# A change to a kernel

A Trainium2 kernel in raw Bass. Each change is traced through the code before it is run; then its result is given, and at the end why.

## The inputs

From the reference program:

~~~python
D_MODEL = 1024
BATCH = 1
SEQ = 1024
DEPTH = 1
MIX_WIDTH = D_MODEL
RET_WIDTH = MIX_WIDTH // 2
RET_HEADS = 4
RET_HEAD_DIM = RET_WIDTH // RET_HEADS
SB_WIDTH = MIX_WIDTH - RET_WIDTH
SB_HEADS = 8
SB_HEAD_DIM = SB_WIDTH // SB_HEADS
IN_PROJ_WIDTH = 4 * RET_WIDTH + 3 * SB_WIDTH
RET_CHUNK = 128
SB_BLOCK = 128
ROPE_BASE = 10000.0
N_EXPERTS = 32
TOP_K = 4
D_FF = D_MODEL
SWIGLU_LIMIT = 7.0
SWIGLU_ALPHA = 1.702
MOE_BLOCK = 128
EPS = 1e-6
kernel_name = "hymba_retention_stickbreaking_moe"
_drawn_inputs = setup_inputs
def setup_inputs(seed: int = 0) -> dict:
    key = jax.random.key(seed)
    ks = jax.random.split(key, 16)
    f32 = jnp.float32
    nrm = lambda k, shape, scale: jax.random.normal(k, shape, f32) * scale
    return {
        "x": nrm(ks[0], (BATCH, SEQ, D_MODEL), 1.0),
        "attn_norm_g": 1.0 + nrm(ks[1], (DEPTH, D_MODEL), 0.02),
        "w_in": nrm(ks[2], (DEPTH, D_MODEL, IN_PROJ_WIDTH), D_MODEL ** -0.5),
        "ret_norm_g": 1.0 + nrm(ks[3], (DEPTH, RET_HEADS, RET_HEAD_DIM), 0.02),
        "sb_q_norm_g": 1.0 + nrm(ks[4], (DEPTH, SB_HEAD_DIM), 0.02),
        "sb_k_norm_g": 1.0 + nrm(ks[5], (DEPTH, SB_HEAD_DIM), 0.02),
        "w_out": nrm(ks[6], (DEPTH, MIX_WIDTH, D_MODEL), MIX_WIDTH ** -0.5),
        "ffn_norm_g": 1.0 + nrm(ks[7], (DEPTH, D_MODEL), 0.02),
        "w_router": nrm(ks[8], (DEPTH, D_MODEL, N_EXPERTS), D_MODEL ** -0.5),
        "b_router": nrm(ks[9], (DEPTH, N_EXPERTS), 0.01),
        "w_gate_up": nrm(ks[10], (DEPTH, N_EXPERTS, D_MODEL, 2 * D_FF), D_MODEL ** -0.5),
        "b_gate_up": nrm(ks[11], (DEPTH, N_EXPERTS, 2 * D_FF), 0.02),
        "w_down": nrm(ks[12], (DEPTH, N_EXPERTS, D_FF, D_MODEL), D_FF ** -0.5),
        "b_down": nrm(ks[13], (DEPTH, N_EXPERTS, D_MODEL), 0.02),
    }
def setup_inputs(seed=0):
    import zlib
    import numpy as np
    out = dict(_drawn_inputs(seed))
    spreads = {}
    factors = {'sb_q_norm_g': 3.553,
     'sb_k_norm_g': 3.606,
     'b_gate_up': 5.857,
     'b_down': 6.631,
     'ret_norm_g': 3.289,
     'b_router': 3.039}
    for name, (base, spread) in spreads.items():
        noise = np.random.default_rng([zlib.crc32(name.encode()), seed]).standard_normal(out[name].shape)
        drawn = base * np.exp(spread * noise) if base else spread * noise
        out[name] = __import__('jax').numpy.asarray(drawn.astype(out[name].dtype))
    for name, factor in factors.items():
        out[name] = (out[name] * factor).astype(out[name].dtype)
    return out
~~~

## The kernel

This version passes the check below. Parts that the changes do not touch are left out, as marked.

~~~python
from contextlib import ExitStack
import numpy as np
import concourse.bass as bass
from concourse import mybir
F32 = mybir.dt.float32
U32 = mybir.dt.uint32
I32 = mybir.dt.int32
BF16 = mybir.dt.bfloat16
F32R = mybir.dt.float32r
ALU = mybir.AluOpType
ACT = mybir.ActivationFunctionType
X = mybir.AxisListType.X
P = 128
S = 1024
D = 1024
NT = S // P
KD = D // P
RH = 4
SH = 8
HD = 64
NIN = 3584
CH = 512
SL = 256
HT = NT // 2
NE = 32
OV = 32
GR = P // OV
RO = 2
CAP = 168
SLOTS = P + RO * OV
NH = 1 + RO
TOPK = 4
NB1 = -(-S // CAP) - 1
NX = TOPK * S // CAP + 1
# ... lines 35 to 40 stand in the diff
C_ID, C_ON, C_MB, C_BO, C_LS, C_CA = (P * i for i in range(6))
C_IO = 6 * P
C_I32 = C_IO + NH * P
C_TID = C_I32 + NE
C_TIL = C_TID + NT
C_GV = C_TIL + NT
C_GO = C_GV + NT * RH
C_TH = C_GO + NT * RH
C_IX = C_TH + NB1
C_SEL = C_IX + NX
C_J = C_SEL + NE + 1
C_KEEP = C_J + 1
C_N = C_KEEP + NH
# ... lines 54 to 84 left out
def layer(nc, x, attn_norm_g, w_in, ret_norm_g, sb_q_norm_g, sb_k_norm_g, w_out, ffn_norm_g,
          w_router, b_router, w_gate_up, b_gate_up, w_down, b_down, consts, rope, out):
    with ExitStack() as ctx:
# ... lines 88 to 91 left out
        def sem(name):
            return ctx.enter_context(nc.semaphore(name))
# ... lines 94 to 98 left out
        mix = sb("mix", [P, 8192])
        work = sb("work", [P, 9728])
        cst = sb("cst", [P, C_N])
        small = sb("small", [P, 1154])
        bank = [ctx.enter_context(nc.psum_tensor(f"bank{i}", [P, 512], F32)) for i in range(8)]
        xn_dram = nc.dram_tensor("xn_scratch", [S, D], F32, kind="Internal").ap()
        ident = cst[:, C_ID:C_ID + P]
        no_key = cst[:, C_MB:C_MB + P]
        block_ones = cst[:, C_BO:C_BO + P]
        before = cst[:, C_LS:C_LS + P]
        ones = cst[:, C_ON:C_ON + P]
        causal = cst[:, C_CA:C_CA + P]
        slot_at = cst[:, C_IO:C_IO + NH * P]
        expert_rows = cst[0:3 * NE, C_SEL:C_SEL + NE + 1]
        quarter = cst[:, C_J:C_J + 1]
        in_block = cst[:, C_KEEP:C_KEEP + NH]
        iota_e = cst[:, C_I32:C_I32 + NE]
        tok_id = cst[:, C_TID:C_TID + NT]
        tile_at = cst[:, C_TIL:C_TIL + NT]
        g_v = cst[:, C_GV:C_GV + NT * RH].rearrange("p (i h) -> p i h", h=RH)
        further = cst[:, C_TH:C_TH + NB1]
        iota_x = cst[:, C_IX:C_IX + NX]
        g_o = cst[:, C_GO:C_GO + NT * RH].rearrange("p (i h) -> p i h", h=RH)
        def region(t, at, *shape):
            n = int(np.prod(shape))
            v = t[:, at:at + n]
            if len(shape) == 1:
                return v
            names = "abcd"[:len(shape)]
            return v.rearrange(f"p ({' '.join(names)}) -> p {' '.join(names)}",
                               **{k: s for k, s in zip(names, shape)})
# ... lines 130 to 165 left out
        x2 = region(work, 2048, 2, D)
        xn2 = region(work, 4096, 2, D)
# ... lines 168 to 176 left out
        brt = small[:, 192:224]
        eps = small[:, 888:889]
        logits = region(small, 224, NT, NE)
# ... lines 180 to 183 left out
        f_m = region(small[:, 898:1026].bitcast(BF16), 0, NT, NE)
        before_b = small[:, 1026:1090].bitcast(BF16)
        ones_b = small[:, 1090:1154].bitcast(BF16)
        ssq2, ms2, rstd2 = small[:, 864:872], small[:, 872:880], small[:, 880:888]
# ... lines 188 to 248 left out
        e_x2 = sem("e_x2")
# ... lines 250 to 252 left out
        e_inv = sem("e_inv")
        e_norm = sem("e_norm")
        e_st = [sem(f"e_st{i}") for i in range(2)]
        e_tr = sem("e_tr")
        e_xf = sem("e_xf")
        e_log = sem("e_log")
        e_logb = sem("e_logb")
        b_ok = sem("b_ok")
        f_step = sem("f_step")
        f_exp = sem("f_exp")
        f_rank = sem("f_rank")
        it_step = sem("it_step")
        l_wrap = sem("l_wrap")
        l_pos = sem("l_pos")
# ... lines 267 to 269 left out
        bias_ok = sem("bias_ok")
        gu_in = [sem(f"gu_in{c}") for c in range(4)]
        dn_in = [sem(f"dn_in{c}") for c in range(2)]
        l_hot = sem("l_hot")
        l_id = sem("l_id")
        l_sum = sem("l_sum")
        l_keep = sem("l_keep")
        l_ok = sem("l_ok")
        g_in = sem("g_in")
# ... lines 279 to 282 left out
        m_gate = sem("m_gate")
        m_up = sem("m_up")
        m_sig = sem("m_sig")
        m_gs = sem("m_gs")
# ... lines 287 to 292 stand in the diff
        c_lo = sem("c_lo")
        b_cast = sem("b_cast")
        b_sub = sem("b_sub")
        m_yo = sem("m_yo")
# ... lines 297 to 353 left out
        hid = region(hx, 0, KD, SLOTS)
# ... lines 355 to 365 left out
        pos = region(hx, 6784, NT, NE + 1)
        twx = region(hx[:, 7048:7048 + NT * (NE + 1) * 3 // 2].bitcast(BF16), 0, NT, NE + 1, 3)
        tw_s = region(hx[:, 7444:7444 + NT * 5 // 2].bitcast(BF16), 0, NT, 5)
        pos_s = region(hx, 7464, NT)
        pos_t = region(small, 840, NT)
        it_base = region(hx, 7472, NI)
        it_low = region(hx, 7472 + NI, NI)
        it_f = region(hx, 7472 + 2 * NI, 2, NI)
        it_i = region(hx, 7472 + 4 * NI, 2, NI).bitcast(I32)
        btab = region(small, 224, NE, 16)
        be = region(small, 736, 16)
        l_raw = region(small, 752, NH)
        idx = small[:, 756:756 + NH].bitcast(U32)
        wsel = small[:, 760:760 + NH]
        idx_sc = small[:, 764:764 + NH].bitcast(U32)
        w_sc = small[:, 768:768 + NH]
# ... lines 382 to 401 stand in the diff
        gu_ring = region(ring, 0, KD, 2048)
        dn_ring = region(ring, 16384, KD, D)
        xr = x[0].rearrange("(i p) d -> i p d", p=P)
        outr = out[0].rearrange("(i p) d -> i p d", p=P)
        out_rows = out[0]
        out_quarters = out[0].rearrange("t (j n) -> (t j) n", j=GR)
        xn_quarters = xn_dram.rearrange("t (j n) -> (t j) n", j=GR)
# ... lines 409 to 414 left out
        def _(sp_eng):
# ... lines 416 to 453 left out
            for i in range(NT):
                e.wait_ge(e_x2, 2 * i + 2)
                e.dma_start(outr[i], x2[:, i % 2]).then_inc(e_st[i % 2], 16)
                e.wait_ge(e_norm, i + 1)
# ... lines 458 to 463 stand in the diff
                    e.wait_ge(m_gu, n * 8 + (2 * c - 6))
                    e.dma_start(gu_ring[:, :, c * 512:(c + 1) * 512], gu_r[x_e, c]).then_inc(gu_in[c], 16)
                for c in range(2):
                    e.wait_ge(m_dn, n * 2 + 2)
                    e.dma_start(dn_ring[:, :, c * 512:(c + 1) * 512], dn_r[x_e, c]).then_inc(dn_in[c], 16)
            with e.Fori(1, NE) as n:
                load_expert(n, n)
            e.wait_ge(it_step, IT_STEPS)
            more = e.value_load(it_i[0:1, 1, NI - 1:NI], min_val=0, max_val=NX - 1)
            with e.If(more > 0):
                with e.Fori(NE, more + NE) as n:
                    load_expert(n, e.value_load(it_i[0:1, 0, bass.ds(n, 1)], min_val=0, max_val=NE - 1))
        @block.gpsimd
        def _(e):
            e.dma_start(brt, b_router.to_broadcast([P, NE])).then_inc(rt_in, 16)
            e.dma_start(wr, w_router[0].rearrange("(k p) n -> p k n", p=P)).then_inc(rt_in, 16)
            for th in range(2):
                for q in range(2 * RH):
                    dst = (rqT if q < RH else rkT)[:, q % RH, :]
                    e.wait_ge(prj_free, NG // 2 * th + q + 1)
                    e.tensor_tensor(dst, dst, prj_tmp[:, q % 2], ALU.add).then_inc(rope_ok, 1)
                for c in range(HT * th, HT * (th + 1)):
# ... lines 486 to 488 left out
                    e.tensor_tensor(ob, ob, rs.unsqueeze(2).to_broadcast([P, RH, P]), ALU.mult).then_inc(r_norm, 1)
            e.wait_ge(r_mix, NT)
            e.wait_ge(prj_free, NG)
            e.memset(dv[0:1, 0], 0.0).then_inc(z_zero, 1)
            e.wait_ge(z_zero, 1)
# ... lines 494 to 502 stand in the diff
            e.wait_ge(e_log, NT)
            e.wait_ge(e_st[0], 128)
# ... lines 505 to 515 stand in the diff
                e.sem_inc(pool_go, 1)
                e.indirect_dma_start(out=out_rows, in_=y_m, in_offset=None, compute_op=ALU.add,
                                     out_offset=bass.IndirectOffsetOnAxis(ap=idx_sc[:, 0:1], axis=0)).then_inc(sc_done, 16)
                for r in range(RO):
                    e.indirect_dma_start(out=out_quarters, in_=y_o[:, r], in_offset=None, compute_op=ALU.add,
                                         out_offset=bass.IndirectOffsetOnAxis(ap=idx_sc[:, 1 + r:2 + r], axis=0))\
                        .then_inc(sc_done, 16)
            def block_dmas(n):
# ... lines 524 to 530 stand in the diff
            e.wait_ge(sc_done, 48 * NE + 48)
            e.wait_ge(g_in, 48 * (NE + 1))
            e.wait_ge(it_step, IT_STEPS)
            more = e.value_load(it_i[0:1, 1, NI - 1:NI], min_val=0, max_val=NX - 1)
            with e.If(more > 0):
                with e.Fori(NE, more + NE) as n:
                    block_dmas(n)
                    e.wait_ge(sc_done, n * 48 + 96)
                    e.wait_ge(g_in, n * 48 + 96)
                    e.sem_inc(pool_go, 1)
        @block.scalar
        def _(e):
            e.dma_start(cst[:, :], consts).then_inc(const_in, 16)
# ... lines 544 to 658 left out
            for i in range(NT):
                e.wait_ge(e_x2, 2 * i + 2)
                if i + 2 < NT:
                    e.dma_start(x_re[:, i % 2], xr[i + 2]).then_inc(xr_in[i % 2], 16)
                if i:
                    e.wait_ge(e_sq, i)
                e.activation(e_dump, x2[:, i % 2], ACT.Square, accum_out=ssq2[:, i:i + 1]).then_inc(e_sq, 1)
                e.wait_ge(e_ms, i + 1)
# ... lines 667 to 673 stand in the diff
            e.activation(f_w, f_w, ACT.Exp).then_inc(f_exp, 1)
            e.wait_ge(e_log, NT)
            e.wait_ge(e_st[0], 128)
# ... lines 677 to 682 stand in the diff
                for h in range(g, 3):
                    rows = slice(h * NE, (h + 1) * NE)
                    cp = e.activation(bias_d[rows], b_raw[rows], ACT.Copy)
                cp.then_inc(b_cast, 1)
# ... lines 687 to 691 left out
            def weigh_rows(n):
# ... lines 693 to 697 left out
                for r in range(RO):
                    e.activation(y_o[:, r], bank[7][:, r * 2 * P:(r + 1) * 2 * P], ACT.Copy,
                                 scale=w_sc[:, 1 + r:2 + r]).then_inc(m_yo, 1)
            def block_act(n):
                for f in range(KD):
# ... lines 703 to 707 left out
                    if 3 <= f < 7:
                        upper(n, f - 2)
                    e.wait_ge(m_hid, n * 8 + (f + 3))
                    e.activation(hid_hi[:, f], hid[:, f, 0:P], ACT.Copy).then_inc(h_hi, 1)
# ... lines 712 to 720 stand in the diff
                    block_act(n)
        @block.tensor
        def _(e):
            def turn_tile(i):
                e.wait_ge(a_norm, i + 1)
                for hf in range(2):
                    m = 2 * i + hf
                    if m >= 4:
                        e.wait_ge(a_hx, m - 3)
                    for q in range(4):
                        mm = e.transpose(bank[4 + m % 4][:, q * P:(q + 1) * P],
                                         x_norm[i % 2][:, (4 * hf + q) * P:(4 * hf + q + 1) * P], ident)
                    mm.then_inc(a_tr, 1)
# ... lines 734 to 736 left out
            e.transpose(bank[3][:, 0:V_N], vec_rows, cst[0:V_N, C_ID:C_ID + V_N]).then_inc(vec_tr, 1)
            def project(g):
# ... lines 739 to 743 left out
                for k in range(KD):
                    if g in (0, NG // 2) and k % 2 == 0:
                        e.wait_ge(xs_lo, 4 * u["th"] + k // 2 + 1)
                    for xs, ws in ((x_hi, w_hi), (x_lo, w_hi), (x_hi, w_lo)):
                        if u["c"] in T_CHUNKS:
                            dst, lhs, rhs = bank[g % 3][:, :], ws[b][:, k, u["s"] * P:(u["s"] + 1) * P], xs[:, k, :]
                        else:
                            dst, lhs, rhs = bank[g % 3][:, 0:SL], xs[:, k, u["s"] * P:(u["s"] + 1) * P], ws[b][:, k, :]
                        mm = e.matmul(dst, lhs, rhs, start=k == 0 and (xs is x_hi and ws is w_hi),
# ... lines 753 to 759 left out
            def retention(th, t):
                c = chunk_at(th, t - 2)
                if c is not None:
                    e.wait_ge(r_norm, c + 1)
                    e.wait_ge(r_k, HT * th + min(t, HT))
                    for h in range(RH):
                        mm = e.transpose(bank[4][:, h * P:(h + 1) * P], o_buf[:, c % 2, h * P:(h + 1) * P], ident)
                    mm.then_inc(r_tr, 1)
                c = chunk_at(th, t - 1)
                if c is not None:
# ... lines 770 to 775 left out
                    for h in range(RH):
                        o = bank[6][:, h * P:(h + 1) * P]
                        mm = e.matmul(o, s_msk[:, c % 2, h * P:(h + 1) * P], rv[:, i, h * P:(h + 1) * P],
                                      start=True, stop=c == 0)
                        if c:
                            mm = e.matmul(o, rqT[:, h, i * P:(i + 1) * P], state[:, h * P:(h + 1) * P],
                                          start=False, stop=True)
                    mm.then_inc(r_out, 1)
                    for h in range(RH):
                        mm = e.matmul(bank[7][:, h * P:(h + 1) * P], k_tok[:, c % 2, h * P:(h + 1) * P],
# ... lines 786 to 837 left out
            def turn_rest(n):
# ... lines 839 to 842 left out
                for t in range(u["n"]):
                    at = u["at"] + t * P
                    mm = e.transpose(bank[4 + n % 2][:, t * P:(t + 1) * P], rem[:, u["row"], at:at + P], ident)
                mm.then_inc(z_tr, 1)
            def values(n):
# ... lines 848 to 853 left out
                for t in range(u["n"]):
                    for m, pr in ((n, slice(0, HD)), (n + 1, slice(HD, P))):
                        h = units[m]["h"]
                        mm = e.matmul(out_bank(u)[pr, cols], dv[:, u["k0"] // P + t, h * HD:(h + 1) * HD],
# ... lines 858 to 875 left out
            def out_proj(i):
                for nh in range(2):
                    g = 2 * i + nh
                    if g >= 4:
                        e.wait_ge(e_x2, g - 3)
                    for k in range(KD):
                        if i == 0:
                            e.wait_ge(es_lo, 10 + k + 1 if nh else (2 if k == 0 else k + 3))
                        elif nh == 0 and k == 0:
                            e.wait_ge(es_lo, 18 + 2 * i)
                        tokens, cols = slice(i * P, (i + 1) * P), slice(nh * CH, (nh + 1) * CH)
                        e.matmul(bank[g % 4][:, :], mix_hi[:, k, tokens], wo_hi[:, k, cols], start=k == 0, stop=False)
                        e.matmul(bank[g % 4][:, :], mix_lo[:, k, tokens], wo_hi[:, k, cols], start=False, stop=False)
                        mm = e.matmul(bank[g % 4][:, :], mix_hi[:, k, tokens], wo_lo[:, k, cols], start=False,
# ... lines 890 to 902 stand in the diff
                if i:
                    e.wait_ge(e_logb, 6 * i - 5)
                for k in range(KD):
                    mm = e.matmul(bank[6][:, 0:NE], xfT[:, i % 2, k, :], wr[:, k, :], start=k == 0, stop=k == KD - 1)
                mm.then_inc(e_log, 1)
# ... lines 908 to 915 left out
            e.wait_ge(e_logb, 6 * NT)
            e.matmul(bank[2][:, 0:NT * NE], before_b, f_m.rearrange("p i e -> p (i e)"), start=True, stop=False,
                     skip_group_check=True)
            for j in range(NT - 1):
                n = NT - 1 - j
                mm = e.matmul(bank[2][:, (j + 1) * NE:NT * NE].rearrange("p (i e) -> p i e", e=NE), ones_b,
                              f_m[:, j:j + 1, :].to_broadcast([P, n, NE]), start=False, stop=j == NT - 2,
                              skip_group_check=True)
            for j in range(NT):
                mm = e.matmul(bank[3][:, 0:NE], ones_b, f_m[:, j, :], start=j == 0, stop=j == NT - 1)
            mm.then_inc(f_rank, 1)
            def token_list():
                for h in range(NH):
                    for i in range(NT):
                        mm = e.matmul(bank[7][:, 5 * h:5 * h + 5], hot[:, i, h * P:(h + 1) * P], tw_s[:, i, :],
                                      start=i == 0, stop=i == NT - 1)
                mm.then_inc(l_sum, 1)
            def turn_tokens():
                for m in range(2):
                    for q in range(4):
                        mm = e.transpose(bank[4 + m][:, q * P:(q + 1) * P], xg[:, (4 * m + q) * P:(4 * m + q + 1) * P], ident)
                    mm.then_inc(g_tr, 1)
                for r in range(RO):
# ... lines 939 to 953 stand in the diff
                return slice(j * OV, (j + 1) * OV)
            def down_bias(t):
                e.matmul(bank[2 + t][:, :], sel, bias_d[:, t * CH:(t + 1) * CH], start=True, stop=False,
                         skip_group_check=True)
            def over_bias():
                for r in range(RO):
                    for j in range(GR):
                        e.matmul(bank[7][quarter_rows(j), r * 2 * P:(r + 1) * 2 * P], sel[:, 0:OV],
                                 bias_d[:, j * 2 * P:(j + 1) * 2 * P], start=r == 0, stop=False, skip_group_check=True)
            def down_main(n, t, k):
# ... lines 964 to 967 left out
                for h, w in ((hid_hi, dn_hi), (hid_lo, dn_hi), (hid_hi, dn_lo)):
                    mm = e.matmul(bank[2 + t][:, :], h[:, k], w[:, t, k], start=False, stop=k == KD - 1 and w is dn_lo,
                                  skip_group_check=True)
                if k == KD - 1:
                    mm.then_inc(m_dn, 1)
# ... lines 973 to 978 left out
            def block_matmuls(n, w, tokens):
                e.wait_ge(g_xT, n * 4 + 4)
                for f in range(KD):
# ... lines 982 to 984 left out
                    for part in range(2):
                        for k in range(KD):
                            mm = e.matmul(bank[f % 2][:, part * CAP:part * CAP + w],
# ... lines 988 to 1001 left out
                e.wait_ge(g_in, n * 48 + 96)
# ... lines 1003 to 1005 left out
                e.wait_ge(l_ok, n + 2)
# ... lines 1007 to 1013 left out
            def block_pe(n):
                tokens = e.value_load(it_i[0:1, 1, bass.ds(n, 1)], min_val=-S, max_val=S)
                def choose(widths):
# ... lines 1017 to 1019 left out
                    half = len(widths) // 2
                    with e.If(tokens <= widths[half - 1]):
                        choose(widths[:half])
# ... lines 1023 to 1031 stand in the diff
                    block_pe(n)
        @block.vector
        def _(e):
            def normalise(i):
                e.wait_ge(a_sq, i + 1)
                e.tensor_scalar(ms[:, i:i + 1], ssq[:, i:i + 1], 1.0 / D, EPS, ALU.mult, ALU.add).then_inc(a_ms, 1)
# ... lines 1038 to 1042 left out
                e.tensor_scalar(x_norm[i % 2], x_in[i % HT], rstd[:, i:i + 1], None, ALU.mult).then_inc(a_norm, 1)
            def to_raw(i):
                if i >= HT:
                    e.wait_ge(xs_lo, KD // 2)
                for hf in range(2):
                    e.wait_ge(a_tr, 2 * i + hf + 1)
# ... lines 1049 to 1072 left out
            def qk_norm(q):
                u = groups[QK[q]]
                c, th = u["c"], u["th"]
                dst = (sqT if c == 4 else skT)[:, u["row"], th * CH:(th + 1) * CH]
# ... lines 1077 to 1079 left out
            def retention(th, t):
# ... lines 1081 to 1097 left out
                if c is not None:
                    e.wait_ge(r_tr, c + 1)
                    dst = mixT[:, 0:RH, c * P:(c + 1) * P]
# ... lines 1101 to 1167 left out
            def remaining(n):
# ... lines 1169 to 1180 left out
                e.tensor_tensor_scan(rem[:, u["row"], u["at"]:u["at"] + u["w"]][:, ::-1], stick[:, n % 4, 0:u["w"]][:, ::-1],
                                     least, left, ALU.mult, with_least).then_inc(z_rem, 1)
# ... lines 1183 to 1194 left out
                        pair_low(n // PAIR + 1, (n % PAIR - 9) // 4)
                if n >= 8 and units[n - 8]["ends"] and units[n - 8]["par"] == 1:
                    chain_out(n - 8)
            e.wait_ge(z_pv, NU)
# ... lines 1199 to 1204 stand in the diff
                    g = 2 * i + nh
                    e.wait_ge(e_prj, g + 1)
                    e.tensor_tensor(x2[:, i % 2, nh * CH:(nh + 1) * CH], bank[g % 4][:, :],
                                    x_re[:, i % 2, nh * CH:(nh + 1) * CH], ALU.add).then_inc(e_x2, 1)
                e.wait_ge(e_sq, i + 1)
                e.tensor_scalar(ms2[:, i:i + 1], ssq2[:, i:i + 1], 1.0 / D, EPS, ALU.mult, ALU.add).then_inc(e_ms, 1)
                e.wait_ge(e_root, i + 1)
                e.reciprocal(rstd2[:, i:i + 1], ms2[:, i:i + 1]).then_inc(e_inv, 1)
            def scaled(i):
                for hf in range(2):
                    e.wait_ge(e_tr, 2 * i + hf + 1)
                    if i >= 2:
                        e.wait_ge(e_log, i - 1)
                    g = vecs[:, V_FG + 4 * hf:V_FG + 4 * hf + 4]
                    e.tensor_tensor(xfT[:, i % 2, 4 * hf:4 * hf + 4, :],
                                    bank[4 + hf][:, :].rearrange("p (k t) -> p k t", t=P),
# ... lines 1221 to 1227 stand in the diff
                e.max_index(top_i[:, i, :].bitcast(U32), top_v[:, i, :], logits[:, i, :]).then_inc(e_logb, 1)
                e.wait_ge(e_logb, 6 * i + 3)
                e.tensor_copy(f_i, top_i[:, i, :].bitcast(U32)).then_inc(e_logb, 1)
                e.wait_ge(e_logb, 6 * i + 4)
                e.tensor_tensor(f_a[:, i], f_i[:, 0:4].unsqueeze(2).to_broadcast([P, 4, NE]),
                                iota_e.unsqueeze(1).to_broadcast([P, 4, NE]), ALU.is_equal).then_inc(e_logb, 1)
                e.wait_ge(e_logb, 6 * i + 5)
                e.tensor_reduce(f_m[:, i, :], f_a[:, i].rearrange("p k e -> p e k"), X, ALU.add).then_inc(e_logb, 1)
            e.tensor_copy(before_b, before).then_inc(b_ok, 1)
            e.tensor_copy(ones_b, ones).then_inc(b_ok, 1)
            e.wait_ge(rt_in, 32)
            done = [0]
            def split(upto):
                for raw, upper, lower in list(split_parts())[done[0]:upto]:
                    done[0] += 1
                    e.wait_ge(es_hi, done[0])
                    e.tensor_tensor(lower, raw, upper.bitcast(F32), ALU.subtract).then_inc(es_lo, 1)
# ... lines 1245 to 1252 left out
                    best(i - 2)
            count = [0]
            def step(ins):
                count[0] += 1
# ... lines 1257 to 1270 stand in the diff
            step(e.tensor_copy(twx[:, :, 0:NE, 1], f_t))
# ... lines 1272 to 1285 stand in the diff
                first = it_base[:, bass.ds(n, 1)]
                e.tensor_scalar(pos_t, rank, first, float(S), ALU.is_lt, ALU.mult).then_inc(l_wrap, 1)
                e.wait_ge(l_wrap, n + 1)
                e.scalar_tensor_tensor(pos_s, rank, first, pos_t, ALU.subtract, ALU.add).then_inc(l_pos, 1)
                e.scalar_tensor_tensor(tw_s[:, :, 2:5], pos[:, :, bass.ds(x_e, 1)].to_broadcast([P, NT, 3]),
                                       it_low[:, bass.ds(n, 1)],
                                       twx[:, :, bass.ds(x_e, 1), :].rearrange("p i o c -> p i (o c)"), ALU.is_ge, ALU.mult)
                e.wait_ge(l_pos, n + 1)
                e.tensor_tensor(hot, pos_s.unsqueeze(2).to_broadcast([P, NT, NH * P]),
                                slot_at.unsqueeze(1).to_broadcast([P, NT, NH * P]), ALU.is_equal).then_inc(l_hot, 1)
            def list_out(n):
                sums = bank[7][:, 0:5 * NH].rearrange("p (h c) -> p h c", c=5)
                e.tensor_reduce(l_raw, sums[:, :, 0:2], X, ALU.add).then_inc(l_id, 1)
                e.tensor_reduce(wsel, sums[:, :, 2:5], X, ALU.add)
                e.wait_ge(l_id, n + 1)
                e.tensor_copy(idx[:, 0:1], l_raw[:, 0:1])
                e.tensor_scalar(idx[:, 1:NH], l_raw[:, 1:NH], float(GR), quarter, ALU.mult, ALU.add).then_inc(l_ok, 1)
            def tokens_out(m):
                if m < 2:
                    g = vecs[:, V_FG + 4 * m:V_FG + 4 * m + 4]
                    e.tensor_tensor(xT[:, 4 * m:4 * m + 4, 0:P], bank[4 + m][:, :].rearrange("p (k t) -> p k t", t=P),
                                    g.unsqueeze(2).to_broadcast([P, 4, P]), ALU.mult).then_inc(g_xT, 1)
                else:
                    r = m - 2
                    g = vecs[:, V_FG:V_FG + KD].rearrange("p (j c) -> p c j", c=2)
                    w = min(OV, CAP - P - r * OV)
                    dst = xT[:, :, P + r * OV:P + r * OV + w].rearrange("p (j c) t -> p c j t", c=2)
                    src = bank[6][:, r * 2 * P:(r + 1) * 2 * P].rearrange("p (c j t) -> p c j t", c=2, j=GR)
                    e.tensor_tensor(dst, src[:, :, :, 0:w], g.unsqueeze(3).to_broadcast([P, 2, GR, w]), ALU.mult)\
                        .then_inc(g_xT, 1)
            built = [0]
            def table(ins):
# ... lines 1318 to 1333 stand in the diff
                              bank[m][:, 0:8 * NE].rearrange("p (j e) -> p e j", e=NE)).then_inc(bias_ok, 1)
# ... lines 1335 to 1344 stand in the diff
            for s_ in (m_up, m_gs, m_hid, m_dn):
# ... lines 1346 to 1374 stand in the diff
                e.tensor_tensor(dn_lo[:, nh, k:k + 2], dn_ring[:, k:k + 2, nh * CH:(nh + 1) * CH],
                                dn_hi[:, nh, k:k + 2].bitcast(F32), ALU.subtract).then_inc(c_lo, 1)
# ... lines 1377 to 1383 stand in the diff
                e.wait_ge(m_bias, n + 1)
                for f in range(KD):
                    b = f % 2
                    e.wait_ge(m_gu, n * 8 + (f + 1))
                    e.wait_ge(m_hid, n * 8 + (f + 1))
                    e.tensor_scalar(g1[:, b], bank[b][:, 0:CAP], be[:, f:f + 1], GLIM, ALU.add, ALU.min)\
                        .then_inc(m_gate, 1)
                    e.tensor_scalar(u1[:, b], bank[b][:, CAP:2 * CAP], be[:, 8 + f:9 + f], GLIM + 1.0,
                                    ALU.add, ALU.min).then_inc(m_up, 1)
                    if f:
                        hidden_low(n, f - 1)
                    e.wait_ge(m_sig, n * 8 + (f + 1))
                    e.wait_ge(m_up, n * 8 + (f + 3))
                    e.tensor_tensor(gs[:, b], g1[:, b], sg[:, b], ALU.mult).then_inc(m_gs, 1)
                    e.wait_ge(m_gs, n * 8 + (f + 3))
                    e.scalar_tensor_tensor(hid[:, f, 0:CAP], u1[:, b], 1.0 - GLIM, gs[:, b], ALU.max, ALU.mult)\
# ... lines 1400 to 1406 stand in the diff
                        lower(n, f - 2)
                    if f == 4:
                        e.wait_ge(l_ok, n + 1)
                        e.wait_ge(m_yo, n * 4 + 4)
                        e.wait_ge(sc_done, n * 48 + 48)
                        e.tensor_copy(idx_sc, idx)
                        e.tensor_tensor(w_sc, wsel, in_block, ALU.mult).then_inc(l_keep, 1)
                        e.wait_ge(l_keep, n + 1)
                        e.wait_ge(l_sum, n + 2)
                        list_out(n + 1)
                hidden_low(n, KD - 1)
                for q in range(5, 8):
                    lower(n, q)
# ... lines 1420 to 1427 stand in the diff
                    block_dve(n, e.value_load(it_i[0:1, 0, bass.ds(n, 1)], min_val=0, max_val=NE - 1))
_INS = ["x", "attn_norm_g", "w_in", "ret_norm_g", "sb_q_norm_g", "sb_k_norm_g", "w_out", "ffn_norm_g",
        "w_router", "b_router", "w_gate_up", "b_gate_up", "w_down", "b_down"]
def kernel(**inputs):
# ... lines 1432 to 1437 left out
    args.append(nc.dram_tensor("out_x", (1, S, D), F32, kind="ExternalOutput").ap())
# ... lines 1439 to 1441 left out
~~~

## The check

Each version is built for the chip and then run in the instruction-level simulator with its race detector on. The run must end, and the outputs must be finite and agree with the reference within bounds. A version can fail by a data race, a semaphore race, a deadlock, NaN or inf, wrong values, a read of memory that it has not written, or a refusal by the build. The simulator fills memory that was never written with NaN and refuses most reads of bytes that still belong to an earlier tile.

## Change 1, to the kernel above

~~~diff
--- before.py
+++ after.py
@@ -35,6 +35,7 @@
 NI = NE + NX
 WIDTHS = (140, CAP)
 IT_STEPS = 18
+F_SPREAD = 13
 EPS = 1e-6
 GLIM = 7.0
 GALPHA = 1.702
@@ -287,6 +288,10 @@
         m_hid = sem("m_hid")
         m_dn = sem("m_dn")
         s_sel = sem("s_sel")
+        h_zero = sem("h_zero")
+        p_hot = sem("p_hot")
+        p_list = sem("p_list")
+        p_idx = sem("p_idx")
         h_hi = sem("h_hi")
         h_lo = sem("h_lo")
         c_hi = sem("c_hi")
@@ -382,20 +387,19 @@
         sel = small[:, 776:840].bitcast(BF16)[0:3 * NE]
         bias_d = cst[:, C_MB:C_MB + D // 2].bitcast(BF16)[0:3 * NE]
         hot = region(work[:, 8192:9728].bitcast(BF16), 0, NT, NH * P)
-        f_a = region(work[:, 9216:9728].bitcast(BF16), 0, NT, 4, NE)
+        f_a = region(cst[:, C_MB:C_MB + D // 2].bitcast(BF16), 0, NT, 4, NE)
         f_b = region(work, 0, NT, 4, NE)
         f_t = region(work, 1024, NT, NE)
         f_n = region(work, 1280, NT, NE)
-        f_r = region(work, 1536, NT, NE)
         f_c = region(work, 1792, NT, NE)
-        f_w = region(work, 8960, NT, 4)
-        f_s = region(work, 8992, NT)
-        f_cnt = region(work, 896, NE)
-        f_over = region(work, 928, NE)
-        f_cum = region(work, 960, NE)
-        f_prior = region(work, 992, NX)
-        f_x = region(work, 0, NX, NE)
-        f_y = region(work, 1024, NX, NE)
+        f_w = region(work, 1536, NT, 4)
+        f_s = region(work, 1568, NT)
+        f_cnt = region(mix, 7744, NE)
+        f_over = region(mix, 7776, NE)
+        f_cum = region(mix, 7808, NE)
+        f_prior = region(mix, 7840, NX)
+        f_x = region(mix, 6144, NX, NE)
+        f_y = region(mix, 6944, NX, NE)
         b_rows = region(work, 4096, 2048)[0:NE]
         b_raw = region(work, 6144, D)[0:3 * NE]
         dn_hi, dn_lo = region(work_r, 0, 2, KD, CH), region(mix_r, 0, 2, KD, CH)
@@ -458,6 +462,8 @@
                 e.dma_start(xnr[i], xn2[:, i % 2]).then_inc(e_st[i % 2], 16)
             e.wait_ge(e_prj, 2 * NT)
             for c in range(4):
+                if c == 2:
+                    e.wait_ge(g_in, 48)
                 e.dma_start(gu_ring[:, :, c * 512:(c + 1) * 512], gu_r[0, c]).then_inc(gu_in[c], 16)
             def load_expert(n, x_e):
                 for c in range(4):
@@ -494,9 +500,10 @@
             for i in range(NT):
                 e.wait_ge(z_shift[i // HT], 48)
                 e.tensor_tensor(dv[:, i], sv[:, i], dv[:, i], ALU.subtract).then_inc(z_dv, 1)
-            def gather():
+            def gather_main():
                 e.indirect_dma_start(out=xg, out_offset=None, in_=xn_dram,
                                      in_offset=bass.IndirectOffsetOnAxis(ap=idx[:, 0:1], axis=0)).then_inc(g_in, 16)
+            def gather_over():
                 for r in range(RO):
                     e.indirect_dma_start(out=xg_o[:, r], out_offset=None, in_=xn_quarters,
                                          in_offset=bass.IndirectOffsetOnAxis(ap=idx[:, 1 + r:2 + r], axis=0)).then_inc(g_in, 16)
@@ -505,11 +512,16 @@
             e.wait_ge(e_st[1], 128)
             for g in range(3):
                 e.dma_start(b_raw[g * NE:(g + 1) * NE], b_down[0]).then_inc(sc_done, 16)
-            e.wait_ge(l_ok, 1)
-            e.wait_ge(e_st[0], 128)
-            e.wait_ge(e_st[1], 128)
             e.wait_ge(e_prj, 16)
-            gather()
+            e.memset(hid, 0.0).then_inc(h_zero, 1)
+            e.wait_ge(p_idx, 1)
+            gather_main()
+            e.wait_ge(p_idx, 2)
+            gather_over()
+            for g in range(1, 3):
+                e.wait_ge(b_cast, g)
+                rows = slice(0, 3 * NE) if g == 1 else slice(2 * NE, 3 * NE)
+                e.tensor_tensor(b_raw[rows], b_raw[rows], bias_d[rows], ALU.subtract).then_inc(b_sub, 1)
             def add_rows(n):
                 e.wait_ge(l_keep, n + 1)
                 e.wait_ge(m_yo, n * 4 + 8)
@@ -524,7 +536,8 @@
                 e.wait_ge(l_ok, n + 2)
                 e.wait_ge(sc_done, n * 48 + 48)
                 e.sem_inc(pool_go, 1)
-                gather()
+                gather_main()
+                gather_over()
                 add_rows(n)
             with e.Fori(0, NE) as n:
                 block_dmas(n)
@@ -667,7 +680,6 @@
                 e.activation(ms2[:, i:i + 1], ms2[:, i:i + 1], ACT.Sqrt).then_inc(e_root, 1)
                 e.wait_ge(e_inv, i + 1)
                 if i >= 2:
-                    e.wait_ge(e_tr, 2 * (i - 1))
                     e.wait_ge(e_st[i % 2], 32 * (i // 2))
                 e.activation(xn2[:, i % 2], x2[:, i % 2], ACT.Copy, scale=rstd2[:, i:i + 1]).then_inc(e_norm, 1)
             e.wait_ge(f_step, 1)
@@ -677,6 +689,7 @@
             e.wait_ge(e_st[1], 128)
             e.dma_start(b_rows, b_gate_up[0]).then_inc(bias_in, 16)
             e.wait_ge(sc_done, 48)
+            e.wait_ge(f_step, F_SPREAD)
             e.activation(bias_d, b_raw, ACT.Copy).then_inc(b_cast, 1)
             for g in range(1, 3):
                 e.wait_ge(b_sub, g)
@@ -712,9 +725,9 @@
                 for q in range(5, 8):
                     upper(n, q)
                 weigh_rows(n)
-            e.wait_ge(it_step, IT_STEPS)
             with e.Fori(0, NE) as n:
                 block_act(n)
+            e.wait_ge(it_step, IT_STEPS)
             more = e.value_load(it_i[0:1, 1, NI - 1:NI], min_val=0, max_val=NX - 1)
             with e.If(more > 0):
                 with e.Fori(NE, more + NE) as n:
@@ -890,13 +903,13 @@
                                       stop=k == KD - 1)
                     mm.then_inc(e_prj, 1)
             def turn(i):
-                e.wait_ge(e_norm, i + 1)
+                e.wait_ge(e_x2, 2 * i + 2)
                 for hf in range(2):
                     if i:
                         e.wait_ge(e_xf, 2 * i - 1 + hf)
                     for q in range(4):
                         k = 4 * hf + q
-                        mm = e.transpose(bank[4 + hf][:, q * P:(q + 1) * P], xn2[:, i % 2, k * P:(k + 1) * P], ident)
+                        mm = e.transpose(bank[4 + hf][:, q * P:(q + 1) * P], x2[:, i % 2, k * P:(k + 1) * P], ident)
                     mm.then_inc(e_tr, 1)
             def route(i):
                 e.wait_ge(e_xf, 2 * i + 2)
@@ -939,15 +952,24 @@
                     for c in range(2):
                         mm = e.transpose(bank[6][:, (2 * r + c) * P:(2 * r + c + 1) * P], xg_o[:, r, c * P:(c + 1) * P], ident)
                     mm.then_inc(g_tr, 1)
-            e.wait_ge(l_hot, 1)
-            token_list()
+            def first_rows(h, dst):
+                for i in range(NT):
+                    mm = e.matmul(dst, hot[:, i, h * P:(h + 1) * P], tw_s[:, i, 0:2], start=i == 0, stop=i == NT - 1)
+                return mm
+            e.wait_ge(p_hot, 1)
+            first_rows(0, bank[7][:, 0:2]).then_inc(p_list, 1)
+            e.wait_ge(p_hot, NH)
+            for r in range(RO):
+                mm = first_rows(1 + r, bank[6][:, 2 * r:2 * r + 2])
+            mm.then_inc(p_list, 1)
             e.wait_ge(bias_in, 16)
             e.wait_ge(e_x2, 16)
             for j in range(16):
                 mm = e.transpose(bank[j // 8][:, (j % 8) * NE:(j % 8 + 1) * NE],
                                  b_rows[:, (j % 8) * 256 + j // 8:(j % 8) * 256 + 256:2], cst[0:NE, C_ID:C_ID + NE])
             mm.then_inc(bias_tr, 1)
-            e.wait_ge(bias_ok, 3)
+            e.wait_ge(l_hot, 1)
+            token_list()
             e.wait_ge(g_in, 48)
             turn_tokens()
             def quarter_rows(j):
@@ -1023,9 +1045,11 @@
                     with e.Else():
                         choose(widths[half:])
                 choose(WIDTHS)
+            e.wait_ge(bias_ok, 3)
             e.wait_ge(it_step, 1)
             with e.Fori(0, NE) as n:
                 block_pe(n)
+            e.wait_ge(it_step, IT_STEPS)
             more = e.value_load(it_i[0:1, 1, NI - 1:NI], min_val=0, max_val=NX - 1)
             with e.If(more > 0):
                 with e.Fori(NE, more + NE) as n:
@@ -1199,6 +1223,7 @@
             def residual(i):
                 e.wait_ge(xr_in[i % 2], 16 * (i // 2 + 1))
                 if i >= 2:
+                    e.wait_ge(e_tr, 2 * (i - 1))
                     e.wait_ge(e_norm, i - 1)
                     e.wait_ge(e_st[i % 2], 32 * (i // 2))
                 for nh in range(2):
@@ -1221,7 +1246,9 @@
                                     g.unsqueeze(2).to_broadcast([P, 4, P]), ALU.mult).then_inc(e_xf, 1)
             def best(i):
                 e.wait_ge(e_log, i + 1)
-                e.tensor_tensor(logits[:, i, :], bank[6][:, 0:NE], brt, ALU.add).then_inc(e_logb, 1)
+                e.wait_ge(e_inv, i + 1)
+                e.scalar_tensor_tensor(logits[:, i, :], bank[6][:, 0:NE], rstd2[:, i:i + 1], brt, ALU.mult, ALU.add)\
+                    .then_inc(e_logb, 1)
                 e.wait_ge(e_logb, 6 * i + 1)
                 e.max(top_v[:, i, :], logits[:, i, :]).then_inc(e_logb, 1)
                 e.wait_ge(e_logb, 6 * i + 2)
@@ -1257,14 +1284,38 @@
                 ins.then_inc(f_step, 1)
                 e.wait_ge(f_step, count[0])
             wide = [P, NT, 4, NE]
+            three = [P, NT, NE]
+            rank = bank[2][:, 0:NT * NE].rearrange("p (i e) -> p i e", e=NE)
             e.wait_ge(e_logb, 6 * NT)
             step(e.tensor_tensor(f_w, top_v[:, :, 0:4], top_v[:, :, 0:1].to_broadcast([P, NT, 4]), ALU.subtract))
+            step(e.tensor_scalar(f_n, f_m, -1.0, 1.0, ALU.mult, ALU.add))
+            e.tensor_copy(tw_s[:, :, 0], tile_at)
+            e.tensor_copy(tw_s[:, :, 1], tok_id[:, 0:1].to_broadcast([P, NT]))
+            def first_hot(h):
+                e.tensor_tensor(hot[:, :, h * P:(h + 1) * P], pos_s.unsqueeze(2).to_broadcast([P, NT, P]),
+                                slot_at[:, h * P:(h + 1) * P].unsqueeze(1).to_broadcast([P, NT, P]), ALU.is_equal)\
+                    .then_inc(p_hot, 1)
+            e.wait_ge(f_rank, 1)
+            step(e.tensor_copy(f_cnt, bank[3][:, 0:NE]))
+            step(e.tensor_scalar(pos_t, tok_id, f_cnt[:, 0:1], None, ALU.add))
+            step(e.scalar_tensor_tensor(pos_t, rank[:, :, 0], -2.0, pos_t, ALU.mult, ALU.add))
+            step(e.tensor_tensor(pos_t, pos_t, f_n[:, :, 0], ALU.mult))
+            step(e.tensor_tensor(pos_s, rank[:, :, 0], pos_t, ALU.add))
+            first_hot(0)
+            first_hot(1)
+            e.wait_ge(p_list, 1)
+            step(e.tensor_reduce(l_raw[:, 0:1], bank[7][:, 0:2], X, ALU.add))
+            e.tensor_copy(idx[:, 0:1], l_raw[:, 0:1]).then_inc(p_idx, 1)
+            first_hot(2)
+            e.wait_ge(p_list, 2)
+            step(e.tensor_reduce(l_raw[:, 1:NH], bank[6][:, 0:2 * RO].rearrange("p (r c) -> p r c", c=2), X, ALU.add))
+            e.tensor_scalar(idx[:, 1:NH], l_raw[:, 1:NH], float(GR), quarter, ALU.mult, ALU.add).then_inc(p_idx, 1)
             e.wait_ge(f_exp, 1)
             step(e.tensor_reduce(f_s, f_w, X, ALU.add))
             step(e.reciprocal(f_s, f_s))
             step(e.tensor_tensor(f_w, f_w, f_s.unsqueeze(2).to_broadcast([P, NT, 4]), ALU.mult))
             step(e.tensor_tensor(f_b, f_a, f_w.unsqueeze(3).to_broadcast(wide), ALU.mult))
-            three = [P, NT, NE]
+            assert count[0] == F_SPREAD
             step(e.tensor_reduce(f_t, f_b.rearrange("p i k e -> p i e k"), X, ALU.add))
             step(e.tensor_copy(twx[:, :, 0:NE, 0], f_t))
             step(e.tensor_tensor(f_t, f_t, twx[:, :, 0:NE, 0], ALU.subtract))
@@ -1272,14 +1323,11 @@
             step(e.tensor_tensor(f_t, f_t, twx[:, :, 0:NE, 1], ALU.subtract))
             step(e.tensor_copy(twx[:, :, 0:NE, 2], f_t))
             step(e.memset(twx[:, :, NE, :], 0.0))
-            e.wait_ge(f_rank, 1)
-            step(e.tensor_copy(f_r, bank[2][:, 0:NT * NE].rearrange("p (i e) -> p i e", e=NE)))
-            step(e.tensor_tensor(f_c, bank[3][:, 0:NE].unsqueeze(1).to_broadcast(three),
-                                 tok_id.unsqueeze(2).to_broadcast(three), ALU.add))
-            step(e.scalar_tensor_tensor(f_c, f_r, -2.0, f_c, ALU.mult, ALU.add))
-            step(e.tensor_scalar(f_n, f_m, -1.0, 1.0, ALU.mult, ALU.add))
+            e.tensor_copy(tw_s[:, :, 2:5], twx[:, :, 0, :]).then_inc(l_hot, 1)
+            step(e.tensor_tensor(f_c, f_cnt.unsqueeze(1).to_broadcast(three), tok_id.unsqueeze(2).to_broadcast(three), ALU.add))
+            step(e.scalar_tensor_tensor(f_c, rank, -2.0, f_c, ALU.mult, ALU.add))
             step(e.tensor_tensor(f_c, f_c, f_n, ALU.mult))
-            step(e.tensor_tensor(pos[:, :, 0:NE], f_r, f_c, ALU.add))
+            step(e.tensor_tensor(pos[:, :, 0:NE], rank, f_c, ALU.add))
             step(e.tensor_copy(pos[:, :, NE:NE + 1], tok_id.unsqueeze(2)))
             def list_hot(n, x_e):
                 rank = pos[:, :, bass.ds(x_e, 1)].rearrange("p i o -> p (i o)")
@@ -1318,16 +1366,9 @@
                 built[0] += 1
                 ins.then_inc(it_step, 1)
                 e.wait_ge(it_step, built[0])
-            e.tensor_copy(f_cnt, bank[3][:, 0:NE])
-            e.tensor_copy(tw_s[:, :, 0], tile_at)
-            e.tensor_copy(tw_s[:, :, 1], tok_id[:, 0:1].to_broadcast([P, NT]))
             e.memset(it_base, 0.0)
             e.memset(it_low, 0.0)
-            table(e.tensor_copy(it_i[:, 1, 0:NE], bank[3][:, 0:NE]))
-            list_hot(0, 0)
-            e.wait_ge(l_sum, 1)
-            list_out(0)
-            e.memset(hid, 0.0)
+            table(e.tensor_copy(it_i[:, 1, 0:NE], f_cnt))
             e.wait_ge(bias_tr, 1)
             for m in range(2):
                 e.tensor_copy(btab[:, :, 8 * m:8 * m + 8],
@@ -1335,10 +1376,11 @@
             e.wait_ge(bias_ok, 2)
             e.tensor_scalar(btab[:, :, 8:16], btab[:, :, 8:16], 1.0, None, ALU.add).then_inc(bias_ok, 1)
             e.wait_ge(bias_ok, 3)
-            for g in range(1, 3):
-                e.wait_ge(b_cast, g)
-                rows = slice(0, 3 * NE) if g == 1 else slice(2 * NE, 3 * NE)
-                e.tensor_tensor(b_raw[rows], b_raw[rows], bias_d[rows], ALU.subtract).then_inc(b_sub, 1)
+            e.wait_ge(l_sum, 1)
+            e.tensor_reduce(wsel, bank[7][:, 0:5 * NH].rearrange("p (h c) -> p h c", c=5)[:, :, 2:5], X, ALU.add)\
+                .then_inc(l_ok, 1)
+            for s_ in (l_wrap, l_pos, l_id):
+                e.sem_inc(s_, 1)
             for m in range(4):
                 e.wait_ge(g_tr, m + 1 if m < 2 else 4)
                 tokens_out(m)
@@ -1346,29 +1388,35 @@
                 e.sem_inc(s_, 2)
             e.sem_inc(m_yo, 4)
             grid = [P, NX, NE]
-            few = region(work, 0, NE, NB1)
-            table(e.tensor_tensor(few, f_cnt.unsqueeze(2).to_broadcast([P, NE, NB1]),
-                                  further.unsqueeze(1).to_broadcast([P, NE, NB1]), ALU.is_gt))
-            table(e.tensor_reduce(f_over, few, X, ALU.add))
-            table(e.tensor_tensor_scan(f_cum, ones[:, 0:NE], f_over, 0.0, ALU.mult, ALU.add))
-            table(e.tensor_tensor(f_x, f_cum.unsqueeze(1).to_broadcast(grid), iota_x.unsqueeze(2).to_broadcast(grid),
-                                  ALU.is_le))
-            table(e.tensor_reduce(it_f[:, 0, NE:NI], f_x, X, ALU.add))
-            table(e.tensor_tensor(f_y, f_x, f_over.unsqueeze(1).to_broadcast(grid), ALU.mult))
-            table(e.tensor_reduce(f_prior, f_y, X, ALU.add))
-            table(e.tensor_tensor(f_prior, iota_x, f_prior, ALU.subtract))
-            table(e.tensor_scalar(it_low[:, NE:NI], f_prior, float(CAP), float(CAP), ALU.mult, ALU.add))
-            table(e.tensor_copy(it_base[:, NE:NI], it_low[:, NE:NI]))
-            table(e.tensor_tensor(f_x, it_f[:, 0, NE:NI].unsqueeze(2).to_broadcast(grid),
-                                  iota_e.unsqueeze(1).to_broadcast(grid), ALU.is_equal))
-            table(e.tensor_tensor(f_y, f_x, f_cnt.unsqueeze(1).to_broadcast(grid), ALU.mult))
-            table(e.tensor_reduce(f_prior, f_y, X, ALU.add))
-            table(e.tensor_tensor(it_f[:, 1, NE:NI], f_prior, it_base[:, NE:NI], ALU.subtract))
-            table(e.tensor_copy(it_f[:, 1, NI - 1:NI], f_cum[:, NE - 1:NE]))
-            table(e.tensor_copy(it_f[:, 0, 0:NE], iota_e))
-            e.tensor_copy(it_i[:, 0, :], it_f[:, 0, :])
-            table(e.tensor_copy(it_i[:, 1, NE:NI], it_f[:, 1, NE:NI]))
-            assert built[0] == IT_STEPS
+            few = region(mix, 6144, NE, NB1)
+            def table_part(f):
+                if f == 0:
+                    table(e.tensor_tensor(few, f_cnt.unsqueeze(2).to_broadcast([P, NE, NB1]),
+                                          further.unsqueeze(1).to_broadcast([P, NE, NB1]), ALU.is_gt))
+                    table(e.tensor_reduce(f_over, few, X, ALU.add))
+                    table(e.tensor_tensor_scan(f_cum, ones[:, 0:NE], f_over, 0.0, ALU.mult, ALU.add))
+                elif f == 2:
+                    table(e.tensor_tensor(f_x, f_cum.unsqueeze(1).to_broadcast(grid), iota_x.unsqueeze(2).to_broadcast(grid),
+                                          ALU.is_le))
+                    table(e.tensor_reduce(it_f[:, 0, NE:NI], f_x, X, ALU.add))
+                elif f == 3:
+                    table(e.tensor_tensor(f_y, f_x, f_over.unsqueeze(1).to_broadcast(grid), ALU.mult))
+                elif f == 4:
+                    table(e.tensor_reduce(f_prior, f_y, X, ALU.add))
+                    table(e.tensor_tensor(f_prior, iota_x, f_prior, ALU.subtract))
+                    table(e.tensor_scalar(it_low[:, NE:NI], f_prior, float(CAP), float(CAP), ALU.mult, ALU.add))
+                    table(e.tensor_copy(it_base[:, NE:NI], it_low[:, NE:NI]))
+                elif f == 5:
+                    table(e.tensor_tensor(f_x, it_f[:, 0, NE:NI].unsqueeze(2).to_broadcast(grid),
+                                          iota_e.unsqueeze(1).to_broadcast(grid), ALU.is_equal))
+                    table(e.tensor_tensor(f_y, f_x, f_cnt.unsqueeze(1).to_broadcast(grid), ALU.mult))
+                elif f == 6:
+                    table(e.tensor_reduce(f_prior, f_y, X, ALU.add))
+                    table(e.tensor_tensor(it_f[:, 1, NE:NI], f_prior, it_base[:, NE:NI], ALU.subtract))
+                    table(e.tensor_copy(it_f[:, 1, NI - 1:NI], f_cum[:, NE - 1:NE]))
+                    table(e.tensor_copy(it_f[:, 0, 0:NE], iota_e))
+                    e.tensor_copy(it_i[:, 0, :], it_f[:, 0, :])
+                    table(e.tensor_copy(it_i[:, 1, NE:NI], it_f[:, 1, NE:NI]))
             def lower(n, q):
                 nh, k = q // 4, q % 4 * 2
                 e.wait_ge(c_hi, n * 8 + (q + 1))
@@ -1377,7 +1425,7 @@
             def hidden_low(n, f):
                 e.wait_ge(h_hi, n * 8 + (f + 1))
                 e.tensor_tensor(hid_lo[:, f], hid[:, f, 0:P], hid_hi[:, f].bitcast(F32), ALU.subtract).then_inc(h_lo, 1)
-            def block_dve(n, x_e):
+            def block_dve(n, x_e, x_next=None, opening=False):
                 e.wait_ge(m_dn, n * 2 + 2)
                 e.tensor_copy(sel, expert_rows[:, bass.ds(x_e, 1)].to_broadcast([3 * NE, P])).then_inc(s_sel, 1)
                 e.tensor_copy(be, btab[:, bass.ds(x_e, 1), :].rearrange("p o j -> p (o j)")).then_inc(m_bias, 1)
@@ -1400,7 +1448,11 @@
                         .then_inc(m_hid, 1)
                     if f == 1:
                         e.wait_ge(l_sum, n + 1)
-                        list_hot(n + 1, e.value_load(it_i[0:1, 0, bass.ds(n + 1, 1)], min_val=0, max_val=NE))
+                        if x_next is None:
+                            x_next = e.value_load(it_i[0:1, 0, bass.ds(n + 1, 1)], min_val=0, max_val=NE)
+                        list_hot(n + 1, x_next)
+                    if opening:
+                        table_part(f)
                     if f == 3:
                         lower(n, 0)
                     if 3 <= f < 7:
@@ -1420,8 +1472,12 @@
                 for m in range(4):
                     e.wait_ge(g_tr, n * 4 + (m + 5 if m < 2 else 8))
                     tokens_out(m)
-            with e.Fori(0, NE) as n:
-                block_dve(n, n)
+            e.wait_ge(h_zero, 1)
+            block_dve(0, 0, 1, True)
+            assert built[0] == IT_STEPS
+            with e.Fori(1, NE - 1) as n:
+                block_dve(n, n, n + 1)
+            block_dve(NE - 1, NE - 1)
             more = e.value_load(it_i[0:1, 1, NI - 1:NI], min_val=0, max_val=NX - 1)
             with e.If(more > 0):
                 with e.Fori(NE, more + NE) as n:
~~~

### Trace

1. Hunks in order.
- `F_SPREAD = 13`; new semaphores `h_zero`, `p_hot`, `p_list`, `p_idx`.
- Scratch moves: `f_a` to `cst`, `f_w`/`f_s` to `work` 1536, `f_cnt`..`f_y` to `mix` 6144 and up; `f_r` goes.
- Sync: chunk 2 of the first gate/up load waits `g_in` 48.
- GpSimd: gather split, `memset(hid)`, `b_sub` subtractions moved here.
- Scalar: `e_tr` wait dropped, `F_SPREAD` wait added, `it_step` wait moved after the loop.
- Tensor: `turn` reads `x2`; `first_rows` into banks 7 and 6; `bias_ok` wait moved, an `it_step` wait added after the loop.
- Vector: `residual` waits `e_tr`; `best` scales by `rstd2`; early expert-0 list; table spread over block 0; block loop peeled.

2. Scratch in `cst`. `f_a` needs 8·4·32 = 1024 bf16, or 512 fp32 columns: 256 to 768, over `no_key`, `block_ones`, `before`, `causal`, ending at `C_IO` = 768. Is `before` still needed when tile 4 lands on columns 512..575? `e.tensor_copy(before_b, before)` stands ahead of the loop that calls `best`, on the same engine, and `best(4)` comes after many waits. The attention constants' users precede `e.wait_ge(z_pv, NU)`. `bias_d` shares these bytes: Scalar writes it after `e.wait_ge(f_step, F_SPREAD)`. The count of `step` calls is `f_w`, `f_n`, `f_cnt`, three on `pos_t`, `pos_s`, two `l_raw` reductions, `f_s`, reciprocal, `f_w`, `f_b`: 13. The thirteenth is the last reader of `f_a`, so the overwrite is ordered.

3. Scratch in `work`. `f_b` is 0..1024, `f_t` 1024..1280, `f_n` 1280..1536, `f_w` 1536..1568, `f_s` 1568..1576, `f_c` 1792..2048: disjoint, and below `x2` at 2048. `hot` takes 8192..9728, which the old `f_a` and `f_w` would have hit; they are gone from there.

4. Scratch in `mix`. NX = 25, so `f_x` is 6144..6944, `f_y` ..7744, `f_cnt` ..7776, `f_over` ..7808, `f_cum` ..7840, `f_prior` ..7865. `dn_lo` is 2·8·512 = 8192, all of `mix`. Does `lower` in block 0 destroy a table in progress? The base is `nh*4096 + k*512`: q=4 writes 4096..5120, q=5 5120..6144, q=6 6144..7168, q=7 the rest. Inside the loop q reaches f−2 = 4 at f=6; q=5 to 7 run after the loop, and `table_part(6)` is over by then. At the front, `f_cnt` is first written after `f_rank`, which TensorE raises behind all of `out_proj`; the Trainium skill's page on TensorE says matmuls complete in program order. The bytes are free.

5. Router arithmetic. `xfT` becomes x2·g; `best` forms bank 6 × `rstd2` + `brt`. The per-token factor commutes with the contraction over D, so the logits agree up to rounding. One PSUM input and a [P,1] SBUF scalar are used; `e_inv` i+1 orders `rstd2`.

6. Reuse of `x2`. Tensor reads `x2[:, i%2]`; `residual(i)` waits `e_tr` 2(i−1), exactly both halves of `turn(i-2)`, then `e_norm` i−1 and the store count. Is there a cycle? `turn(i-2)` needs `e_xf` up to 2(i−3)+2, from `scaled(i-3)`, and `e_x2` 2(i−2)+2, both from earlier vector trips. The exact tensor loop is left out; the old path already ordered `turn` against a later `e_norm` through `e_tr`. No back edge shows. `xn2` is no longer read by Tensor, so Scalar's dropped wait guarded nothing that remains; its `e_st` wait covers the DMA.

7. Early list. `pos_t` = tok + cnt, then −2·rank + that, times (1−m); `pos_s` = rank + result. That equals the old `pos` column for expert 0, and with base 0 `list_hot` adds nothing. `tw_s` columns 0 and 1 are written before the stepped chain and `p_hot`; columns 2:5 are not read by `first_rows`. Handshake: `p_hot` 1 → bank 7 → `p_list` 1 → `p_idx` 1; `first_hot(2)` makes `p_hot` 3 = NH → bank 6 → `p_list` 2 → `p_idx` 2. Vector issues `first_hot(2)` after waiting only for `p_list` 1, so no cycle.

8. PSUM banks. Vector keeps reading bank 2 through `pos`. Does Tensor write bank 2 meanwhile? It uses 7, 6, then 0 and 1, then 7 after `l_hot` 1, then 4, 5, 6 after `g_in` 48. Bank 2's next writer is `down_bias` inside the blocks, behind `bias_ok` 3 and `it_step` 1, both raised after `pos`. Bank 7 is read at step 8 before `l_hot`; bank 6 at step 9 before `l_hot`. Banks 0 and 1 are reused only after `bias_ok` 3. No collision. Bank 6 opens two groups one after the other, the first finished, so the cleared bits do no harm.

9. `l_hot` and weights. `tw_s[:, :, 2:5]` copies `twx[:, :, 0, :]` after all three columns are stepped. With `it_low` 0 the old mask was always 1, so the values match. `l_sum` 1 gives `wsel` and `l_ok` 1; `idx` was filled earlier. `l_wrap`, `l_pos`, `l_id` are raised by 1, so `list_hot(1)` finds its 2 after its own increment.

10. GpSimd order. `e_log`, `e_st[0]` 128 and `e_st[1]` 128 still precede, and 4 tiles · 2 stores · 16 = 128, so `xn_dram` is complete before the gather. `memset(hid)` covers `hx` 0..1536 after `e_log` NT and `e_prj` 16, behind the router and projection readers; some `hx` aliases are left out. Vector waits `h_zero` before writing `hid`. Does `b_cast` deadlock? GpSimd waits it after the gathers; Scalar's first cast needs `f_step` 13, which needs Tensor and Exp only. Row chain: `b_sub` 1 over 0..96, Scalar casts rows 32..96, `b_cast` 2, `b_sub` 2 over 64..96, `b_cast` 3. Each link waits for the other engine, which also meets the Trainium skill's GPSIMD warning about consecutive Pool instructions. All operands are in SBUF.

11. Scalar without the early `it_step`. `upper` writes `dn_hi`, `work` 0..8192, over `f_*`, `b_rows`, `b_raw`. `b_raw` is finished by `b_sub` 2. The others finish before vector's block 0. The lines of `block_act` with the first `upper` are left out; the printed later ones fall at f ≥ 3, where the activation chain needs vector's m_gate and `m_hid` of block 0. The printed `m_hid` wait n·8+3 at f=0 already needs vector's first product. No conflict is shown.

12. Tables. Calls: 1 + 3 + 2 + 1 + 4 + 2 + 5 = 18 = `IT_STEPS`. `f_over`, `f_cum`, `f_x` feed parts in order, each `table` waiting. Block 0 gets `x_next` 1, trips 1..30 get n+1, and block 31 loads `it_i[0,0,32]`, long written. Tensor's loads for n < 32 read row 1, written at `it_step` 1; its tail waits 18, as do Scalar, Sync and GpSimd.

13. `list_out(1)` rewrites `idx` at f=4: are the first gathers done? Vector passed `g_tr` 4, which follows Tensor's `g_in` 48. Sync's wait on `g_in` 48 at chunk 2 depends on vector's list, not on any gate/up chunk. Closed.

14. Forecast: no fault found. The riskiest access is the table scratch inside `dn_lo`; it closes because `lower` reaches q=6 only in `for q in range(5, 8)`, after `table_part(6)`. Remaining doubt lies in the unseen `hx` aliases and loop orders.

Verdict before the run: it passes the check (chance of passing: 85 in 100).

### Result

The version failed with a data race.

~~~text
RaceCondition: Serialization hazard (Pool instruction with Q7 core 4 reading SBUF partitions 64-79 then Pool instruction with Q7 core 0 reading SBUF partitions 64-79): the earlier instruction completes at semaphore $201 >= 48 and engine Pool has only waited for $201 >= 0 when the current instruction issues; two Q7 cores both reading, or both writing, the same 16 SBUF partitions at the same time can corrupt data and hang the Pool engine (seen on trn2 hardware). Make the Pool engine wait for the earlier instruction's completion before it issues the current one.
Earlier instruction:
I-408 :  PL DMACopy out=[dt.float32@hx_set+6528:[[8192, 128], [1, 256]]] in=[dt.float32@xn_scratch_set:[[256, 4096], [1, 256]], dt.uint32@small_set+758:[[1154, 128], [1, 1]], R[Pool_last_index_406]] queue=qPoolDynamic mode=Copy oob_is_err=True cce_op=AluOpType.bypass single_packet=False ant_dge_precooked=False  update:S[g_in]+=16
Current instruction:
I-412 :  PL TensorTensor wait:S[b_cast]>=2 out=[dt.float32@work_set+628736:[[9728, 32], [1, 1024]]] in=[dt.float32@work_set+628736:[[9728, 32], [1, 1024]], dt.bfloat16@cst_set+171008:[[2664, 32], [1, 1024]]] op=AluOpType.subtract  update:S[b_sub]++1
~~~

## Trying a fix

The message pairs two Pool instructions. I-408 is the last gather of `gather_over()`: its index operand is `small` column 758, that is `idx[:, 2:3]` over 128 partitions, so Q7 core 4 reads partitions 64-79. I-412 is the moved `b_sub` subtraction with `g == 2`: its rows are 64 to 95, cores are counted from that start, and core 0 reads partitions 64-79. I-408 completes at `g_in` 48. Pool has waited only for `p_idx` and `b_cast` 2, which comes from `f_step`, `sc_done` and `b_sub` 1, none of them behind the gathers. Moving the subtractions from Vector to GpSimd set it off. Pool must wait for all three gathers, `g_in` 48. Before the loop, one wait covers both passes. The two subtractions are already ordered through `b_sub` 1 and `b_cast` 2.

~~~diff
--- before.py
+++ after.py
@@ -519,4 +519,5 @@
             e.wait_ge(p_idx, 2)
             gather_over()
+            e.wait_ge(g_in, 48)
             for g in range(1, 3):
                 e.wait_ge(b_cast, g)
~~~

Three gathers of 16 give exactly 48, all issued before the wait and none needing a later Pool instruction, so it cannot deadlock. Later gathers come after it in Pool's order. The next index reads at partitions 64-79 follow `l_ok` 2, which Vector raises after `h_hi`, behind Scalar's wait for `b_sub` 2; that closes the opposite pairing. What remains is a fault in later code that this early stop hid, perhaps among left-out aliases or in the peeled blocks. Chance of passing: 77 in 100.

The patched version passed the check.

The pass confirms that with Pool's wait for `g_in` 48 the reported pair is ordered and that no fault lay hidden behind it in this check; the patched version was not run on a chip. It cures the fault and keeps the subtractions on GpSimd. It gives up the overlap of the gathers with the first subtraction, which starts at partition 0 and did not need the wait; a wait before the second trip alone would keep it, untested.

## Why change 1 failed

The rule comes from the message: two Q7 cores must not both read, or both write, the same 16 SBUF partitions at once. A Pool wait that carries the earlier instruction's completion, directly or through another engine, excludes it. Before the change, Vector ran these subtractions, so no second Pool core met those partitions. A chip can be harmed: the hazard is real on trn2, though an overlap in any particular run is not shown.

The trace in hindsight. Step 10 went wrong. It says of the row chain "Each link waits for the other engine, which also meets the Trainium skill's GPSIMD warning about consecutive Pool instructions". That tests one subtraction against the other, and never tests either against the gathers printed just above. That warning, as the skill page states it, covers a read of partitions that a different core wrote. Two reads of different tensors, `idx` and `b_raw`, fall under the message's rule instead.

Given that rule, the printed code was enough: the index read spans 128 partitions, the second trip starts at `2 * NE`, and Pool has no `g_in` wait between them. Of `b_cast`, the same step asked only whether it could deadlock. It did not ask whether `b_cast` carries the completion of the gathers.

Step 11 is loose where it says that `b_raw` is finished by `b_sub` 2: Scalar's last cast still reads rows 64 to 95 of it after that. This is not the reported fault, and the check of the patched version found nothing there.

Step 14 then ranked the table scratch as the riskiest access and passed over the moved Pool instructions. The counts in steps 2 and 12, 13 steps and 18 table calls, hold.

To carry over. When compute work is moved onto GpSimd, list the partitions each Q7 core reads or writes, counted from each operand's start, and compare them with earlier Pool instructions, indirect DMA index reads included. Where a different core meets the same 16 partitions, both reading or both writing, look for a Pool wait or an explicit Pool drain that carries the earlier instruction's own completion.
